# A change to a kernel

A Trainium2 kernel in raw Bass. Each change is traced through the code before it is run; then its result is given, and at the end why.

## The inputs

From the reference program:

~~~python
D_MODEL = 1024
BATCH = 1
SEQ = 512
DEPTH = 2
N_A_LAYERS = max(1, DEPTH // 2)
N_B_LAYERS = DEPTH - N_A_LAYERS
SSM_GROUP = 16
SSM_GROUPS = D_MODEL // SSM_GROUP
SSM_STATE = 64
STEP_MIN = 1e-3
STEP_MAX = 1e-1
N_HEADS = 16
QK_NOPE_DIM = 64
QK_ROPE_DIM = 32
QK_DIM = QK_NOPE_DIM + QK_ROPE_DIM
V_DIM = 64
Q_LORA_RANK = 384
KV_LORA_RANK = 256
ROPE_THETA = 10000.0
Q_BLOCK = 128
D_FF = -(-8 * D_MODEL // (3 * 256)) * 256
EPS = 1e-6
NEG_INF = -1e30
HEAD_DIM = 64
D_MIX = D_MODEL
HA = (D_MIX // 2) // (2 * HEAD_DIM)
HB = (D_MIX // 4) // HEAD_DIM
HC = (D_MIX // 4) // HEAD_DIM
WA = HA * 2 * HEAD_DIM
WB = HB * HEAD_DIM
WC = HC * HEAD_DIM
ROT_DIM = HEAD_DIM // 4
ROPE_THETA_2 = 500000.0
LN_EPS = 1e-5
SUBLN_EPS = 1e-5
DEEPNORM_ALPHA = (2 * DEPTH) ** 0.25
DEEPNORM_BETA = (8 * DEPTH) ** -0.25
SPLIT_SIZES = (WA, WA, WA, WA, WB, WB, WB, HB, WB, WC, WC, WC, WC)
VALUE_SEGMENTS = (2, 6, 11)
D_IN = sum(SPLIT_SIZES)
_drawn_inputs = setup_inputs
def setup_inputs(seed=0):
    out = dict(first_inputs(seed))
    for name, value in second_inputs(seed + 1).items():
        if name != "x":
            out[name + "_2"] = value
    return out
def setup_inputs(seed=0):
    import zlib
    import numpy as np
    out = dict(_drawn_inputs(seed))
    spreads = {}
    factors = {'mix_norm': 5.955,
     'ffn_norm': 2.876,
     'ssm_lambda_re': 8.0,
     'ssm_b_re': 3.227,
     'ssm_b_im': 3.226,
     'ssm_c_re': 3.194,
     'ssm_c_im': 3.221,
     'kv_in_norm': 8.0,
     'mla_kv_a_norm': 8.0,
     'mla_k_nope_norm': 8.0,
     'mla_k_rope_norm': 8.0,
     'mla_q_a_norm': 8.0,
     'mla_q_nope_norm': 8.0,
     'mla_q_rope_norm': 8.0,
     'ln_in_g_2': 2.726,
     'b_forget_2': 52.044,
     'lambda_q1_2': 2.934,
     'lambda_k1_2': 2.923,
     'lambda_q2_2': 8.0,
     'lambda_k2_2': 2.732,
     'subln_g_2': 8.0}
    for name, (base, spread) in spreads.items():
        noise = np.random.default_rng([zlib.crc32(name.encode()), seed]).standard_normal(out[name].shape)
        drawn = base * np.exp(spread * noise) if base else spread * noise
        out[name] = jnp.asarray(drawn.astype(out[name].dtype))
    for name, factor in factors.items():
        out[name] = (out[name] * factor).astype(out[name].dtype)
    return out
~~~

## The kernel

This version passes the check below. Parts that the changes do not touch are left out, as marked.

~~~python
import math
from contextlib import ExitStack
import numpy as np
import concourse.bass as bass
from concourse import mybir
F32 = mybir.dt.float32
F32R = mybir.dt.float32r
I32 = mybir.dt.int32
ACT = mybir.ActivationFunctionType
ALU = mybir.AluOpType
AX = mybir.AxisListType.X
P = 128
S = 512
D = 1024
KD = D // P
# ... lines 16 to 19 left out
NPAIR = NG // 2
# ... lines 21 to 23 left out
NH, DN, DR, DV = 16, 64, 32, 64
KQ, KKV = 3, 2
EPS = 1e-6
LN_EPS = 1e-5
ALPHA = 4.0 ** 0.25
# ... lines 29 to 52 left out
SM = {n: k for k, n in enumerate(
    "step lrs decay sarg carg sin cos lis t den rden am fr fi r2 r4 r8 p2r p2i p4r p4i tpool u0r u0i u1r u1i".split())}
HEAD = 64
# ... lines 56 to 61 left out
        self.eng, self.sem, self.base, self.k = eng, sem, 0, 0
# ... lines 63 to 80 left out
class Stage:
    def __init__(self, name, base, turns, pattern, rows, first_tile):
        self.name, self.base, self.turns, self.pattern = name, base, turns, pattern
        self.rows, self.first_tile = rows, first_tile
        self.n = len(pattern)
    def block(self, i, u):
        return self.base + self.n * i + u
# ... lines 88 to 92 left out
        self.nc, self.base, self.size, self.at = nc, base, size, 0
    def tensor(self, name, shape, dtype=F32):
        words = 1
        for n in shape[1:]:
            words *= n
        offset = self.base + self.at
        self.at += (words * 4 + 31) // 32 * 32
        assert self.at <= self.size, f"{name}: {self.at} of {self.size} bytes"
        return self.nc.alloc_sbuf_tensor_at(name, shape, dtype, offset=offset)
def build(nc, x_in, pos, vec, con, ssm_par, ssm_b, ssm_c, ssm_d, w_in, w_glu, w_gu0, w_dn0, w_a, w_q, w_k, w_v, w_o, w_gu1, w_dn1,
          w_p0, w_out0, w_p1, w_out1, w_bf, lam_in, out):
    stages = {}
    order = []
    at = 0
# ... lines 107 to 115 left out
        st = Stage(name, at, turns, pattern, w, first)
        stages[name] = st
# ... lines 118 to 120 left out
    tiles = {}
    n = 0
    for st in order:
        tiles[st.name] = n
        if st.name != "b" and st.name[:-1] not in ("v", "mixed"):
            n += st.turns * st.n // (3 if st.name.startswith("dn") else 1)
    KB = 1024
# ... lines 128 to 132 left out
    xT = everywhere.tensor("xT", [P, KD, S])
    raw = everywhere.tensor("raw", [P, 4, KD * P])
    wh = everywhere.tensor("wh", [P, 2, KD * P], F32R)
    wl = everywhere.tensor("wl", [P, 2, KD * P], F32R)
    vecs = everywhere.tensor("vecs", [P, NVEC])
    tiny = everywhere.tensor("tiny", [P, 64])
    xH = shared.tensor("xH", [P, KD, S], F32R)
    xL = shared.tensor("xL", [P, KD, S], F32R)
    common = Region(nc, rest[0], 24 * KB)
    R = common.tensor("R", [P, S])
    VM = Region(nc, common.base + common.at, 8 * KB).tensor("VM", [P, 2, QP, P])
    acc = common.tensor("acc", [P, S])
    sd = common.tensor("sd", [P, S])
    sq_at = common.base + common.at
    sq = common.tensor("sq", [P, 2, S])
    u_mem = Region(nc, common.base + common.at, 4 * KB)
    T = common.tensor("T", [P, 4, S])
# ... lines 150 to 155 left out
    def const(name):
        return cons[:, CON[name][0]:CON[name][1]]
# ... lines 158 to 166 left out
    def column(name, k=0):
        return vecs[:, VEC[name] + k:VEC[name] + k + 1]
# ... lines 169 to 172 left out
    par = s5.tensor("par", [P, 3, NPAIR])
    sm = s5.tensor("sm", [P, len(SM), NPAIR])
# ... lines 175 to 190 left out
    core = Region(nc, shared.base, 32 * KB)
# ... lines 192 to 260 left out
    def out_bank(layer, n):
        return banks[(tiles[f"out{layer}"] + n) % 4 if n else 7][:, :]
    def q_scale(slot):
        return -0.125 if slot < 6 else 1.0
    def value_bank(layer, half, j):
        return banks[4 + j if half else (tiles[f"out{layer}"] + j) % 4][:, :]
    def half_of(side):
# ... lines 268 to 273 stand in the diff
    u_dram = nc.dram_tensor("u_dram", (NG, GK, CH, NCH), F32, kind="Internal").ap()
    def halves(h):
        return slice(h * NS, (h + 1) * NS)
# ... lines 277 to 280 left out
    with ExitStack() as ctx:
        sems = {}
        def sem(name):
            if name not in sems:
                sems[name] = ctx.enter_context(nc.semaphore(name))
            return sems[name]
        banks = [ctx.enter_context(nc.psum_tensor(f"bank{n}", [P, S], F32)) for n in range(8)]
        w_loaded = [sem(f"w_loaded{n}") for n in range(4)]
        w_high, w_split, w_used, evicted = sem("w_high"), sem("w_split"), sem("w_used"), sem("evicted")
        high_ready, h_ready, sq_ready, x_ready = sem("high_ready"), sem("h_ready"), sem("sq_ready"), sem("x_ready")
        stat_ready, sd_ready = sem("stat_ready"), sem("sd_ready")
        block = ctx.enter_context(nc.Block())
        @block.sync
        def _(sp):
            def load(st, i, u):
                kts, k0 = st.pattern[u]
                slot = (st.base + u) % 4
                sp.wait_ge(w_split, st.block(i, u) + 1)
# ... lines 299 to 324 left out
            sp.dma_start(skip[:, :], ssm_d).then_inc(sem("mix_loaded"), 16)
            sp.dma_start(lam_par[:, :], lam_in).then_inc(sem("mix_loaded"), 16)
            sp.dma_start(wbf[:, :, :].rearrange("p a b -> p (a b)"), w_bf).then_inc(sem("mix_loaded"), 16)
# ... lines 328 to 371 left out
            for j in range(KD):
                sp.wait_ge(sem("ln_h"), 8 * 2 + j + 1)
                sp.dma_start(out[j * P:(j + 1) * P, :], xT[:, j, :]).then_inc(sem("out_written"), 16)
            sp.wait_ge(sem("out_written"), 16 * KD)
        @block.gpsimd
        def _(pool):
            step = Steps(pool, sem("pool_steps"))
            def make_v(q):
# ... lines 380 to 391 left out
                nc.gpsimd.tensor_tensor(v1, v1, t, ALU.subtract).then_inc(sem("v_ready"), 1)
            def v(name):
                return sm[:, SM[name], :]
            def cmul(outr, outi, ar, ai, br, bi, t):
                step(nc.gpsimd.tensor_tensor(outr, ar, br, ALU.mult))
                step(nc.gpsimd.tensor_tensor(t, ai, bi, ALU.mult))
                step(nc.gpsimd.tensor_tensor(outr, outr, t, ALU.subtract))
# ... lines 399 to 406 stand in the diff
            cmul(v("p2r"), v("p2i"), v("cos"), v("sin"), v("cos"), v("sin"), v("tpool"))
# ... lines 408 to 420 left out
            pool.sem_inc(sem("phases_ready"), 1)
# ... lines 422 to 427 left out
            pool.sem_inc(sem("phases_ready"), 1)
# ... lines 429 to 435 left out
            pool.sem_inc(sem("zeroed"), 1)
            for q in range(1, NQ):
                make_v(q)
            for j in range(KD):
                pool.wait_ge(sem("x_perm"), j + 1)
                nc.gpsimd.tensor_copy(xT[:, j, :].rearrange("p (c m) -> p c m", m=CH),
                                      T[:, j % 4, :].rearrange("p (m c) -> p c m", m=CH)).then_inc(x_ready, 1)
            pool.wait_ge(sem("hid_used0"), 1)
# ... lines 444 to 450 stand in the diff
                pool.memset(cq_exact[:, :].bitcast(F32), 1.0).then_inc(sem("rows_one"), 1)
# ... lines 452 to 460 left out
        def _(act):
            def ahead(st, i, u, last):
                v = u + 2
                if v >= st.n:
                    v -= st.n
                    if not last:
                        i = i + 1
                    elif st.name in following:
                        st, i = following[st.name], 0
                    else:
                        return
                split_high(st, i, v)
            def split_high(st, i, u):
                b, kts = st.block(i, u), st.pattern[u][0]
                act.wait_ge(w_loaded[(st.base + u) % 4], st.landed(i, u))
                act.wait_ge(w_used, b + 1)
                nc.scalar.activation(wh[:, (st.base + u) % 2, 0:kts * P], raw[:, (st.base + u) % 4, 0:kts * P],
                                     ACT.Copy).then_inc(w_high, 1)
            step = Steps(act, sem("act_steps"))
            def output_high(pair):
                act.wait_ge(sem("pair_out"), pair + 1)
                nc.scalar.activation(kvH[:, pair, :], banks[6][:, :], ACT.Copy).then_inc(sem("ot_high"), 1)
            def prepare(n, k, gain, hi):
                if n:
                    act.wait_ge(x_ready, 8 * (n - 1) + k + 1)
                nc.scalar.activation(hi[:, k, :], xT[:, k, :], ACT.Identity, scale=column(gain, k)).then_inc(high_ready, 1)
                if isinstance(k, int) and k >= 2 or n:
                    act.wait_ge(sem("sq_used"), 8 * n + k - 1)
                nc.scalar.activation(sq[:, k % 2, :], xT[:, k, :], ACT.Square).then_inc(sq_ready, 1)
            def deviation(n, scale, eps):
                nc.scalar.preload_act_table(ACT.Sqrt)
                act.wait_ge(stat_ready, n + 1)
                nc.scalar.activation(sd[:, :], banks[7][:, :], ACT.Sqrt, scale=scale, bias=tiny[:, eps:eps + 1]).then_inc(sd_ready, 1)
            def inverse_root(o, bank, scale, made, eps=0):
                step(nc.scalar.activation(o, bank, ACT.Ln, scale=scale, bias=tiny[0:o.shape[0], eps:eps + 1]))
                nc.scalar.activation(o, o, ACT.Exp, scale=-0.5).then_inc(made, 1)
# ... lines 497 to 505 stand in the diff
                act.wait_ge(sem(f"x_loaded{k // 2}"), 16)
                prepare(0, k, "mix0", xH)
# ... lines 508 to 514 stand in the diff
                if k == 3:
                    split_high(stages["w_in"], 0, 1)
            act.wait_ge(sem("sq_used"), KD)
            inverse_root(R[:, :], banks[7][:, :], 1.0 / D, sd_ready)
            def copy_w(q):
                for h in range(4):
# ... lines 521 to 523 left out
                    nc.scalar.activation(WM[:, h // 2, (h % 2) * 4:(h % 2) * 4 + 4, :].rearrange("p a b -> p (a b)"),
                                         banks[4 + h % 2][:, :], ACT.Copy).then_inc(sem("w_ready"), 1)
# ... lines 526 to 594 left out
            def ahead_only(name):
                st = stages[name]
                repeat(act, st.turns, lambda i, last: [ahead(st, i, u, last) for u in range(st.n)])
            def probs(H, s, j):
# ... lines 599 to 601 left out
                nc.scalar.activation(Pb[s][:, POFF[j]:POFF[j] + n], banks[j % 2][:, 0:n], ACT.Exp, scale=-1.0,
                                     bias=nmax[:, s, j:j + 1], accum_out=den[:, s, j:j + 1]).then_inc(sem("probs_ready"), 1)
# ... lines 604 to 616 left out
            def latent_root(n):
                o, scale = ((qst[0], 1.0 / (KQ * P)), (qst[1], 1.0 / (KKV * P)), (root, 1.0))[n]
# ... lines 619 to 695 left out
            for h in range(NH):
# ... lines 697 to 710 left out
                    if j == 2 and s and pair + 2 < NH // 2:
                        key_root(pair + 2)
# ... lines 713 to 749 stand in the diff
                    ahead(st, n // 4, n % 4, n >= 4)
                    act.wait_ge(w_used, st.base + n + 3)
                    slot = n if n < 4 else n + 4
                    nc.scalar.activation(qk[:, slot, :], banks[(tiles[st.name] + n) % 4][:, :], ACT.Copy, scale=q_scale(slot))\
                      .then_inc(evicted, 1)
                t = T[0:4, :, :]
                nc.scalar.preload_act_table_set("natural_log_exp_and_others")
                act.wait_ge(sem("fz_ready"), layer + 1)
                step(nc.scalar.activation(t[:, 1, :], t[:, 0, :], ACT.Abs))
                step(nc.scalar.activation(t[:, 1, :], t[:, 1, :], ACT.Exp, scale=-1.0))
                nc.scalar.activation(t[:, 1, :], t[:, 1, :], ACT.Ln, bias=1.0).then_inc(sem("fl_ready"), 1)
                st = stages[f"v{layer}"]
                for n in range(8):
                    ahead(st, n // 4, n % 4, n >= 4)
                    if n % 4 == 3:
                        half = n // 4
                        act.wait_ge(w_used, st.base + n + 3)
# ... lines 767 to 770 left out
                def least_probs(s, side):
# ... lines 772 to 776 left out
                    nc.scalar.activation(Pm[side][:, POFF[j]:POFF[j] + w], banks[side][:, 0:w], ACT.Exp, scale=-1.0,
                                         bias=least[:, j, side:side + 1], accum_out=total[:, j, side:side + 1])\
                      .then_inc(sem("shares_ready"), 1)
                def evict_mixed(u):
# ... lines 781 to 784 left out
                    nc.scalar.activation(to, banks[2 + u % 2 if u < 12 else 7][:, :], ACT.Copy,
                                         scale=q_scale(slot) if kind == "qk" else 1.0).then_inc(sem("mixed_evicted"), 1)
# ... lines 787 to 841 left out
                def stick_logs(p, u):
                    for side in range(2):
# ... lines 844 to 850 left out
                        nc.scalar.activation(l, l, ACT.Ln, bias=1.0).then_inc(sem("stick_log"), 1)
# ... lines 852 to 876 left out
                gated_high(6)
# ... lines 878 to 885 stand in the diff
            def ahead(st, i, u, last):
                v = u + 2
                if v >= st.n:
                    v -= st.n
                    if not last:
                        i = i + 1
                    elif st.name in following:
                        st, i = following[st.name], 0
                    else:
                        return
                split_low(st, i, v)
            def split_low(st, i, u):
                b, kts, s = st.block(i, u), st.pattern[u][0], (st.base + u) % 2
                dve.wait_ge(w_high, b + 1)
                nc.vector.tensor_tensor(wl[:, s, 0:kts * P], raw[:, (st.base + u) % 4, 0:kts * P],
                                        wh[:, s, 0:kts * P].bitcast(F32), ALU.subtract).then_inc(w_split, 1)
            def prepare(n, k, gain, hi, lo, made=None):
                dve.wait_ge(high_ready, (8 * n + k + 1) if made is None else made)
                nc.vector.scalar_tensor_tensor(lo[:, k, :], xT[:, k, :], column(gain, k), hi[:, k, :].bitcast(F32),
                                               ALU.mult, ALU.subtract).then_inc(h_ready, 1)
# ... lines 906 to 920 left out
            dve.sem_inc(w_split, 4)
            dve.sem_inc(stat_ready, 1)
            dve.sem_inc(evicted, 4)
            dve.sem_inc(sem("glu_used"), 2)
            for name, n in (("q_used", 1), ("kv_used", 1), ("probs_ready", 2), ("transposed", 8)):
                dve.sem_inc(sem(name), n)
            step(nc.vector.memset(tiny[:, :], 0.0))
            step(nc.vector.memset(tiny[:, 0:1], EPS))
            nc.vector.memset(tiny[:, 1:2], LN_EPS).then_inc(sem("tiny_ready"), 1)
# ... lines 930 to 933 left out
            def cmul(outr, outi, ar, ai, br, bi, t):
# ... lines 935 to 939 left out
                tt(outi, outi, t, ALU.add)
            def reduced(o, angle, phase, t):
                step(nc.vector.tensor_scalar(t, angle, phase, 1 / TWO_PI, ALU.add, ALU.mult))
                step(nc.vector.tensor_scalar(t, t, ROUND, ROUND, ALU.add, ALU.subtract))
                step(nc.vector.scalar_tensor_tensor(o, t, -PI_A, angle, ALU.mult, ALU.add))
                step(nc.vector.scalar_tensor_tensor(o, t, -PI_B, o, ALU.mult, ALU.add))
                step(nc.vector.scalar_tensor_tensor(o, t, -PI_C, o, ALU.mult, ALU.add))
# ... lines 947 to 953 stand in the diff
            step(reduced(v("sarg"), v("lis"), 0.0, v("t")))
            reduced(v("carg"), v("lis"), math.pi / 2, v("t")).then_inc(sem("angle_ready"), 1)
            def denominator():
                tt(v("den"), lr, lr, ALU.mult)
                tt(v("t"), li, li, ALU.mult)
# ... lines 959 to 966 stand in the diff
                tt(ai, v("decay"), v("sin"), ALU.mult)
                step(nc.vector.tensor_scalar(v("am"), ar, -1.0, None, ALU.add))
                tt(fr, v("am"), lr, ALU.mult)
                tt(v("t"), ai, li, ALU.mult)
                tt(fr, fr, v("t"), ALU.add)
# ... lines 972 to 1068 left out
                    dve.wait_ge(sem("mix_loaded"), 48)
# ... lines 1070 to 1194 left out
            def normalise(tiles_of):
                for n in tiles_of:
                    dve.wait_ge(sem("latroot_ready"), 1 if n < KQ else 2 if n < 5 else 3)
                    gain = column("q_a", n) if n < KQ else column("kv_a", n - KQ) if n < 5 else column("k_rope")
                    scale = qst[0] if n < KQ else qst[1] if n < 5 else root
# ... lines 1200 to 1225 left out
            scale = 1.0 / math.sqrt(DN + DR)
# ... lines 1227 to 1293 left out
            def add_to_x(name, after):
                st = stages[name]
                blocks = 3 if name.startswith("dn") else 1
                for j in range(KD):
                    for b in range(blocks):
                        ahead(st, j // 4, j % 4 * blocks + b, j >= 4)
                    dve.wait_ge(w_used, st.block(j // 4, j % 4 * blocks + blocks - 1) + 3)
                    step(nc.vector.tensor_tensor(xT[:, j, :], bank(st, j % 4), xT[:, j, :], ALU.add))
# ... lines 1302 to 1341 stand in the diff
                dve.wait_ge(h_ready, 56 + 16 * m)
# ... lines 1343 to 1349 stand in the diff
                def rope(n):
                    if n == 0:
# ... lines 1352 to 1354 left out
                    step(nc.vector.tensor_tensor(sd[:, :], banks[4 + n % 2][:, :], rope_sin, ALU.mult))
                    step(nc.vector.tensor_tensor(tile, tile, rope_cos, ALU.mult))
                    nc.vector.tensor_tensor(tile, tile, sd[:, :], ALU.add).then_inc(sem("roped"), 1)
# ... lines 1358 to 1363 left out
                def forget_rows():
# ... lines 1365 to 1370 left out
                    for n in range(2):
# ... lines 1372 to 1374 left out
                        ins = nc.vector.tensor_tensor(fg_low[n][:, :, :], whole, fg_high[:, :, :].bitcast(F32), ALU.subtract)
                        if n == 0:
                            step(ins)
                    ins.then_inc(sem("fg_ready"), 1)
# ... lines 1379 to 1385 stand in the diff
                    if n == 0:
# ... lines 1387 to 1389 left out
                    if n % 4 == 3:
                        half = n // 4
                        dve.wait_ge(w_used, st.base + n + 3)
# ... lines 1393 to 1473 left out
                gate(6)
# ... lines 1475 to 1488 stand in the diff
                s, (kts, k0) = (st.base + u) % 2, st.pattern[u]
                pe.wait_ge(w_split, st.block(i, u) + 5)
                for kt in range(kts):
                    k = kt + (k0 if st.name.startswith("dn") else 0)
                    if tile_ready:
                        pe.wait_ge(h_ready, tile_ready + kt)
                    w = slice(kt * P, (kt + 1) * P)
                    nc.tensor.matmul(bank, wh[:, s, w], hi[:, k, :], start=first and kt == 0, stop=False)
                    nc.tensor.matmul(bank, wh[:, s, w], lo[:, k, :], start=False, stop=False)
                    ins = nc.tensor.matmul(bank, wl[:, s, w], hi[:, k, :], start=False, stop=last and kt == kts - 1)
                ins.then_inc(w_used, 1)
            def project(name, hi, lo, tile_ready=None, after_first=None):
                st = stages[name]
                def turn(i, first=False):
                    for u in range(st.n):
                        pe.wait_ge(evicted, tiles[name] + st.n * i + u + 1)
                        product(st, i, u, hi, lo, banks[(tiles[name] + u) % 4][:, :],
                                tile_ready=tile_ready if first and u == 0 else None)
# ... lines 1507 to 1513 left out
            def statistic(n):
                pe.wait_ge(acc_from, 8 * n + 8)
                nc.tensor.matmul(banks[7][:, :], const("ones"), acc[:, :], start=True, stop=True).then_inc(stat_ready, 1)
# ... lines 1517 to 1635 left out
            for u in range(2, st.n):
                pe.wait_ge(evicted, tiles["w_glu"] + u + 1)
                product(st, 0, u, zH, zL, banks[(tiles["w_glu"] + u) % 4][:, :])
            def glu_turn(i, last):
                for u in range(st.n):
# ... lines 1641 to 1646 stand in the diff
                st = stages[name]
                def turn(i, last):
                    for u in range(st.n):
                        kts, k0 = st.pattern[u]
                        pe.wait_ge(sem("hid_split"), KF * layer + k0 + kts)
                        tile = tiles[name] + u // 3
# ... lines 1653 to 1658 stand in the diff
                pair, s = h // 2, h % 2
                if j == 0:
# ... lines 1661 to 1817 left out
                    if h == NH - 1 and j % 2:
                        output_part(1, range(j - 1, j + 1))
# ... lines 1820 to 1847 stand in the diff
                    if n >= 2:
                        pe.wait_ge(sem("roped"), 8 * layer + n - 1)
                    nc.tensor.matmul(banks[4 + n % 2][:, :], const("rotate"), qk[:, n if n < 4 else n + 4, :], start=True, stop=True)\
# ... lines 1851 to 1860 stand in the diff
                    half, s = n // 4, (st.base + n) % 2
                    pe.wait_ge(w_split, st.base + n + 5)
                    for kt in range(2):
                        k = n % 4 * 2 + kt
                        w = slice(kt * S, (kt + 1) * S)
                        for j in range(QT):
                            if k == 0 and half == 0:
                                pe.wait_ge(evicted, tiles[f"out{layer}"] + j + 1)
                            if k == 0 and j == 0 and half:
                                pe.wait_ge(sem("roped"), 8 * layer + 8)
                                pe.wait_ge(sem("fz_ready"), layer + 1)
# ... lines 1872 to 1876 left out
                    ins.then_inc(w_used, 1)
# ... lines 1878 to 1924 left out
                def weigh(m):
# ... lines 1926 to 1932 left out
                    for k in range(QT):
# ... lines 1934 to 1937 left out
                        for side in range(2):
                            at = S + (2 * (m - 4) + side) * HEAD
# ... lines 1940 to 1946 left out
                    nc.tensor.matmul(banks[7][:, :], const("ones"), sq[:, h % 2, :], start=True, stop=True).then_inc(sem("pair_stat"), 1)
# ... lines 1948 to 1993 left out
                def stick_out(p):
                    pe.wait_ge(sem("stick_weights"), 12 * layer + 6 * p + 6)
                    pe.wait_ge(sem("gated"), 8 * layer + 6 + p)
                    for k in range(QT):
                        for side in range(2):
                            at = 768 + (2 * p + side) * HEAD
# ... lines 2000 to 2034 left out
                def output_part(u, ks):
                    s, o = (st.base + u) % 2, out_bank(layer, u)
                    if ks[0] == 0:
                        pe.wait_ge(w_split, st.base + u + 5)
                        pe.wait_ge(sem("mixed_evicted"), 16 * layer + 16)
                    for k in ks:
                        w = slice(k * P, (k + 1) * P)
                        pe.wait_ge(h_ready, 57 + 16 * layer + k)
# ... lines 2043 to 2045 left out
                    if ks[-1] == KD - 1:
                        ins.then_inc(w_used, 1)
# ... lines 2048 to 2051 left out
                output_part(0, range(7, KD))
                output_part(1, range(4, KD))
# ... lines 2054 to 2059 stand in the diff
    return np.ascontiguousarray(w.reshape(k // P, P, n // P, P).transpose(2, 1, 0, 3).reshape(n, k))
def _pairs_of(w):
# ... lines 2062 to 2103 left out
def kernel(**inputs):
# ... lines 2105 to 2135 left out
    par = np.stack([_states(a) for a in (g["ssm_lambda_re"][0], g["ssm_lambda_im"][0], log_step)], 1).reshape(P, -1)
# ... lines 2137 to 2179 left out
~~~

## The check

Each version is built for the chip and then run in the instruction-level simulator with its race detector on. The run must end, and the outputs must be finite and agree with the reference within bounds. A version can fail by a data race, a semaphore race, a deadlock, NaN or inf, wrong values, a read of memory that it has not written, or a refusal by the build. The simulator fills memory that was never written with NaN and refuses most reads of bytes that still belong to an earlier tile.

## Change 1, to the kernel above

~~~diff
--- before.py
+++ after.py
@@ -268,6 +268,11 @@
         return slice(side * HEAD, (side + 1) * HEAD)
     lam_par = common.tensor("lam_par", [HEAD, 8])
     wbf = common.tensor("wbf", [P, 2, KD * 4])
+    wbfH = common.tensor("wbfH", [P, 2, KD * 4], F32R)
+    wbfL = common.tensor("wbfL", [P, 2, KD * 4], F32R)
+    CENTRED = (0, 1, 3, 2, 4, 5, 6, 7)
+    square_sum = T[:, 0, :]
+    squares = (sq[:, 0, :], sq[:, 1, :], T[:, 1, :], T[:, 2, :])
     lat = Oall[:, :, :].rearrange("p a b -> p (a b)")
     def latent(n):
         return lat[:, n * S:(n + 1) * S]
@@ -399,8 +404,8 @@
                 step(nc.gpsimd.tensor_tensor(outi, ar, bi, ALU.mult))
                 step(nc.gpsimd.tensor_tensor(t, ai, br, ALU.mult))
                 step(nc.gpsimd.tensor_tensor(outi, outi, t, ALU.add))
-            pool.wait_ge(sem("decay_ready"), 1)
-            pool.wait_ge(sem("sin_ready"), 1)
+            pool.wait_ge(sem("factors_ready"), 2)
+            pool.wait_ge(sem("factors_ready"), 3)
             for a, b in (("r2", "decay"), ("r4", "r2"), ("r8", "r4")):
                 step(nc.gpsimd.tensor_tensor(v(a), v(b), v(b), ALU.mult))
             pool.sem_inc(sem("phases_ready"), 1)
@@ -444,7 +449,7 @@
             pool.dma_start(posI[:, :], pos.to_broadcast([P, S])).then_inc(sem("pos_loaded"), 16)
             pool.dma_start(means[:, :], con[:, CON["mean_even"][0]:CON["fold"][1]]).then_inc(sem("means_loaded"), 16)
             for layer in range(2):
-                pool.wait_ge(sem("ln_mean"), layer + 1)
+                pool.wait_ge(sem("ln_delta"), layer + 1)
                 for to, name in ((rope_cos, "cosA"), (rope_sin, "sinA")):
                     pool.dma_start(to, con[:, CON[name][0]:CON[name][1]]).then_inc(sem("rope_loaded"), 16)
                 pool.wait_ge(sem("fg_ready"), layer + 1)
@@ -497,9 +502,9 @@
             nc.scalar.preload_act_table_set("natural_log_exp_and_others")
             act.wait_ge(sem("tiny_ready"), 1)
             act.wait_ge(sem("par_loaded"), 16)
-            nc.scalar.activation(sm[:, SM["step"], :], par[:, 2, :], ACT.Exp).then_inc(sem("step_ready"), 1)
+            nc.scalar.activation(sm[:, SM["step"], :], par[:, 2, :], ACT.Exp).then_inc(sem("factors_ready"), 1)
             act.wait_ge(sem("lrs_ready"), 1)
-            nc.scalar.activation(sm[:, SM["decay"], :], sm[:, SM["lrs"], :], ACT.Exp).then_inc(sem("decay_ready"), 1)
+            nc.scalar.activation(sm[:, SM["decay"], :], sm[:, SM["lrs"], :], ACT.Exp).then_inc(sem("factors_ready"), 1)
             nc.scalar.preload_act_table(ACT.Sin)
             act.wait_ge(sem("vecs_loaded"), 16)
             for k in range(KD):
@@ -508,7 +513,7 @@
                 if k == 0:
                     act.wait_ge(sem("angle_ready"), 1)
                     nc.scalar.activation(sm[:, SM["sin"]:SM["sin"] + 2, :], sm[:, SM["sarg"]:SM["sarg"] + 2, :], ACT.Sin)\
-                      .then_inc(sem("sin_ready"), 1)
+                      .then_inc(sem("factors_ready"), 1)
                     nc.scalar.preload_act_table_set("natural_log_exp_and_others")
                 if k == 1:
                     split_high(stages["w_in"], 0, 0)
@@ -713,37 +718,52 @@
                 if pair and s == 0:
                     output_high(pair - 1)
             output_high(NH // 2 - 1)
+            act.wait_ge(sem("mix_loaded"), 48)
+            nc.scalar.activation(wbfH[:, :, :], wbf[:, :, :], ACT.Copy).then_inc(sem("small_ready"), 1)
             act.wait_ge(sem("lam_sums"), 1)
-            nc.scalar.activation(tiny[:, 8:12], banks[7][:, 0:4], ACT.Exp).then_inc(sem("lam_exp"), 1)
+            nc.scalar.activation(tiny[:, 8:12], banks[7][:, 0:4], ACT.Exp).then_inc(sem("small_ready"), 1)
             st = stages["w_o"]
             for j in range(KD):
                 ahead(st, j // 4, j % 4, j >= 4)
                 prepare(3, j, "ffn1", xH)
             feed_forward(1, 3)
-            ahead_only("dn1")
-            def layer_norm(m, last=False):
+            def layer_norm(m, name, last=False):
+                st = stages[name]
+                blocks = 3 if name.startswith("dn") else 1
                 nc.scalar.preload_act_table_set("natural_log_exp_and_others")
-                act.wait_ge(sem("ln_mean_made"), m + 1)
-                nc.scalar.activation(sd[:, :], banks[7][:, :], ACT.Copy, scale=1.0 / D).then_inc(sem("ln_mean"), 1)
-                for k in range(KD):
-                    act.wait_ge(sem("ln_centred"), 8 * m + k + 1)
-                    if m or k >= 2:
-                        act.wait_ge(sem("ln_sq_used"), 8 * m + k - 1)
-                    nc.scalar.activation(sq[:, k % 2, :], xT[:, k, :], ACT.Square).then_inc(sem("ln_sq"), 1)
-                act.wait_ge(sem("ln_sq_used"), 8 * m + 8)
-                inverse_root(R[:, :], banks[7][:, :], 1.0 / D, sem("ln_root"), eps=1)
+                def centred_square(n):
+                    at = CENTRED.index(n)
+                    act.wait_ge(sem("ln_centred"), 8 * m + at + 1)
+                    if at >= 4:
+                        act.wait_ge(sem("ln_sq_used"), 7 * m + at - 3)
+                    nc.scalar.activation(squares[at % 4], xT[:, n, :], ACT.Square).then_inc(sem("ln_sq"), 1)
+                for n in range(KD):
+                    for b in range(blocks):
+                        if n < KD - 1 or b < blocks - 1:
+                            ahead(st, n // 4, n % 4 * blocks + b, n >= 4)
+                    if n == 2:
+                        act.wait_ge(sem("ln_part"), m + 1)
+                        nc.scalar.activation(sd[:, :], banks[7][:, :], ACT.Copy, scale=1.0 / (2 * P)).then_inc(sem("ln_mean"), 1)
+                    for k in {3: (0, 1, 3), 4: (2, 4), 5: (5,), 6: (6,), 7: (7,)}.get(n, ()):
+                        centred_square(k)
+                act.wait_ge(sem("ln_delta"), m + 1)
+                nc.scalar.activation(sd[:, :], banks[7][:, :], ACT.Square, scale=1.0 / D).then_inc(sem("ln_delta_square"), 1)
+                act.wait_ge(sem("ln_variance"), m + 1)
+                inverse_root(R[:, :], sd[:, :], 1.0, sem("ln_root"), eps=1)
                 shift = ("ln_in_b", "ln_b0", "ln_b1")[m]
                 for k in range(KD):
                     act.wait_ge(sem("ln_scaled"), 8 * m + k + 1)
                     if last:
                         nc.scalar.activation(xT[:, k, :], xT[:, k, :], ACT.Identity, bias=column(shift, k)).then_inc(sem("ln_h"), 1)
-                    else:
-                        nc.scalar.activation(xH[:, k, :], xT[:, k, :], ACT.Identity, bias=column(shift, k)).then_inc(sem("ln_high"), 1)
+                        continue
+                    nc.scalar.activation(xH[:, k, :], xT[:, k, :], ACT.Identity, bias=column(shift, k)).then_inc(sem("ln_high"), 1)
+                    if k == 4:
+                        ahead(st, 1, 4 * blocks - 1, True)
             def evict(st, i, u, to, func=ACT.Copy):
                 ahead(st, i, u, i == st.turns - 1)
                 act.wait_ge(w_used, st.block(i, u) + 3)
                 return nc.scalar.activation(to, banks[(tiles[st.name] + u) % 4][:, :], func)
-            layer_norm(0)
+            layer_norm(0, "dn1")
             for layer in range(2):
                 st = stages[f"qk{layer}"]
                 for n in range(8):
@@ -878,8 +898,7 @@
                 stick_weights(1, 1)
                 stick_weights(1, 2)
                 gated_high(7)
-                ahead_only(f"out{layer}")
-                layer_norm(layer + 1, layer == 1)
+                layer_norm(layer + 1, f"out{layer}", layer == 1)
         @block.vector
         def _(dve):
             step = Steps(dve, sem("dve_steps"))
@@ -947,7 +966,7 @@
                 step(nc.vector.tensor_scalar(o, o, phase, PI_IN, ALU.add, ALU.min))
                 return nc.vector.tensor_scalar(o, o, -PI_IN, None, ALU.max)
             dve.wait_ge(sem("par_loaded"), 16)
-            dve.wait_ge(sem("step_ready"), 1)
+            dve.wait_ge(sem("factors_ready"), 1)
             lr, li = par[:, 0, :], par[:, 1, :]
             nc.vector.tensor_tensor(v("lrs"), lr, v("step"), ALU.mult).then_inc(sem("lrs_ready"), 1)
             tt(v("lis"), li, v("step"), ALU.mult)
@@ -959,8 +978,8 @@
                 tt(v("den"), v("den"), v("t"), ALU.add)
                 step(nc.vector.reciprocal(v("rden"), v("den")))
             def input_gain():
-                dve.wait_ge(sem("decay_ready"), 1)
-                dve.wait_ge(sem("sin_ready"), 1)
+                dve.wait_ge(sem("factors_ready"), 2)
+                dve.wait_ge(sem("factors_ready"), 3)
                 ar, ai = pw[:, 0, 0, :], pw[:, 1, 0, :]
                 fr, fi = pf[:, 0, 0, :], pf[:, 1, 0, :]
                 tt(ar, v("decay"), v("cos"), ALU.mult)
@@ -1302,40 +1321,104 @@
                     dve.sem_inc(evicted, 1)
                     dve.sem_inc(x_ready, 1)
                     after(j)
-            def sum_x(k):
-                if k == 0:
-                    step(nc.vector.tensor_copy(acc[:, :], xT[:, 0, :]))
-                else:
-                    step(nc.vector.tensor_tensor(acc[:, :], acc[:, :], xT[:, k, :], ALU.add))
-                if k == KD - 1:
-                    dve.sem_inc(sem("ln_sum"), 1)
             output_low(NH // 2 - 1)
             dve.wait_ge(sem("mix_loaded"), 48)
-            nc.vector.tensor_tensor(tiny[0:HEAD, 4:8], lam_par[:, 0:4], lam_par[:, 4:8], ALU.mult).then_inc(sem("lam_products"), 1)
+            nc.vector.tensor_tensor(tiny[0:HEAD, 4:8], lam_par[:, 0:4], lam_par[:, 4:8], ALU.mult).then_inc(sem("small_split"), 1)
+            dve.wait_ge(sem("small_ready"), 1)
+            nc.vector.tensor_tensor(wbfL[:, :, :], wbf[:, :, :], wbfH[:, :, :].bitcast(F32), ALU.subtract).then_inc(sem("small_split"), 1)
             add_to_x("w_o", lambda j: prepare(3, j, "ffn1", xH, xL))
-            dve.wait_ge(sem("lam_exp"), 1)
+            dve.wait_ge(sem("small_ready"), 2)
             for layer in range(2):
                 e = 8 + 2 * layer
                 step(nc.vector.tensor_tensor(tiny[:, 20 + layer:21 + layer], tiny[:, e + 1:e + 2], tiny[:, e:e + 1], ALU.subtract))
                 step(nc.vector.tensor_scalar(tiny[:, 20 + layer:21 + layer], tiny[:, 20 + layer:21 + layer], -LAM_INIT[layer], None, ALU.add))
                 step(nc.vector.tensor_scalar(tiny[:, 22 + layer:23 + layer], column(f"subln{layer}"), 1.0 - LAM_INIT[layer], None, ALU.mult))
             feed_forward(1, 3)
-            add_to_x("dn1", sum_x)
-            def layer_norm(m, last=False):
+            def layer_norm(m, name, bank_of, last=False):
                 gain, shift = (("ln_in_g", "ln_g0", "ln_g1")[m], ("ln_in_b", "ln_b0", "ln_b1")[m])
+                st = stages[name]
+                blocks = 3 if name.startswith("dn") else 1
+                def block_ahead(n, b):
+                    ahead(st, n // 4, n % 4 * blocks + b, n >= 4)
+                def centred(ins):
+                    ins.then_inc(sem("ln_centred"), 1)
+                    dve.wait_ge(sem("ln_centred"), 8 * m + CENTRED.index(made) + 1)
+                def add_square(n):
+                    at = CENTRED.index(n)
+                    dve.wait_ge(sem("ln_sq"), 8 * m + at + 1)
+                    if at == 0:
+                        ins = nc.vector.tensor_copy(square_sum, squares[0])
+                    else:
+                        ins = nc.vector.tensor_tensor(square_sum, square_sum, squares[at % 4], ALU.add)
+                    ins.then_inc(sem("ln_sq_used"), 1)
+                    dve.wait_ge(sem("ln_sq_used"), 7 * m + at + 1)
+                for n in range(KD):
+                    x = xT[:, n, :]
+                    if n == 3:
+                        dve.wait_ge(sem("ln_mean"), m + 1)
+                        for made in range(2):
+                            centred(nc.vector.tensor_tensor(xT[:, made, :], xT[:, made, :], sd[:, :], ALU.subtract))
+                        step(nc.vector.tensor_tensor(acc[:, :], xT[:, 0, :], xT[:, 1, :], ALU.add))
+                    if n == 4:
+                        made = 2
+                        centred(nc.vector.tensor_tensor(xT[:, 2, :], xT[:, 2, :], sd[:, :], ALU.subtract))
+                        step(nc.vector.tensor_tensor(acc[:, :], acc[:, :], xT[:, 2, :], ALU.add))
+                    if n >= 3:
+                        if name.startswith("dn"):
+                            step(nc.vector.tensor_tensor(x, x, sd[:, :], ALU.subtract))
+                        else:
+                            step(nc.vector.scalar_tensor_tensor(x, x, ALPHA, sd[:, :], ALU.mult, ALU.subtract))
+                    if n >= 4:
+                        step(nc.vector.tensor_tensor(acc[:, :], acc[:, :], xT[:, n - 1, :], ALU.add))
+                    for k in {4: (0, 1), 5: (3, 2, 4), 6: (5,), 7: (6,)}.get(n, ()):
+                        add_square(k)
+                    if n == KD - 1:
+                        dve.sem_inc(sem("ln_sum"), 1)
+                    for b in range(blocks - 1):
+                        block_ahead(n, b)
+                    dve.wait_ge(w_used, st.block(n // 4, n % 4 * blocks + blocks - 1) + 3)
+                    if n >= 3 or name.startswith("dn"):
+                        ins = nc.vector.tensor_tensor(x, x, bank_of(n), ALU.add)
+                    else:
+                        ins = nc.vector.scalar_tensor_tensor(x, x, ALPHA, bank_of(n), ALU.mult, ALU.add)
+                    if n >= 3:
+                        made = n
+                        centred(ins)
+                    else:
+                        step(ins)
+                    dve.sem_inc(evicted, 1)
+                    if n == 1:
+                        step(nc.vector.tensor_tensor(acc[:, :], xT[:, 0, :], xT[:, 1, :], ALU.add))
+                        dve.sem_inc(sem("ln_sum"), 1)
+                    if n < KD - 1:
+                        block_ahead(n, blocks - 1)
+                def level(k):
+                    nc.vector.scalar_tensor_tensor(xT[:, k, :], banks[7][:, :], -1.0 / D, xT[:, k, :], ALU.mult, ALU.add)\
+                      .then_inc(sem("ln_level"), 1)
+                def scale(k):
+                    dve.wait_ge(sem("ln_level"), 8 * m + k + 1)
+                    nc.vector.scalar_tensor_tensor(xT[:, k, :], xT[:, k, :], column(gain, k), R[:, :], ALU.mult, ALU.mult)\
+                      .then_inc(sem("ln_scaled"), 1)
                 def low(k):
                     dve.wait_ge(sem("ln_high"), 8 * m + k + 1)
                     nc.vector.scalar_tensor_tensor(xL[:, k, :], xT[:, k, :], column(shift, k), xH[:, k, :].bitcast(F32),
                                                    ALU.add, ALU.subtract).then_inc(h_ready, 1)
-                dve.wait_ge(sem("ln_mean"), m + 1)
-                for k in range(KD):
-                    nc.vector.tensor_tensor(xT[:, k, :], xT[:, k, :], sd[:, :], ALU.subtract).then_inc(sem("ln_centred"), 1)
+                dve.wait_ge(sem("ln_delta_square"), m + 1)
+                level(0)
+                level(1)
+                dve.wait_ge(sem("ln_stat"), m + 1)
+                nc.vector.scalar_tensor_tensor(sd[:, :], banks[6][:, :], 1.0 / D, sd[:, :], ALU.mult, ALU.subtract).then_inc(sem("ln_variance"), 1)
+                level(2)
+                level(3)
                 dve.wait_ge(sem("ln_root"), m + 1)
                 for k in range(KD):
-                    nc.vector.scalar_tensor_tensor(xT[:, k, :], xT[:, k, :], column(gain, k), R[:, :], ALU.mult, ALU.mult)\
-                      .then_inc(sem("ln_scaled"), 1)
+                    scale(k)
+                    if k + 4 < KD:
+                        level(k + 4)
                     if k and not last:
                         low(k - 1)
+                    if k == 5 and not last:
+                        block_ahead(KD - 1, blocks - 1)
                 if last:
                     return
                 low(KD - 1)
@@ -1343,7 +1426,7 @@
                 for k in range(KD):
                     nc.vector.tensor_scalar(xT[:, k, :], xT[:, k, :], column(shift, k), None, ALU.add).then_inc(sem("ln_h"), 1)
                 dve.wait_ge(sem("ln_h"), 8 * m + 8)
-            layer_norm(0)
+            layer_norm(0, "dn1", lambda n: banks[(tiles["dn1"] + n) % 4][:, :])
             for layer in range(2):
                 lam, sub_gain = tiny[:, 20 + layer:21 + layer], tiny[:, 22 + layer:23 + layer]
                 st = stages[f"qk{layer}"]
@@ -1379,7 +1462,7 @@
                     dve.wait_ge(sem("fg_ready"), layer + 1)
                 dve.wait_ge(sem("bf_ready"), layer + 1)
                 bias = vecs[0:4, VEC[f"bf{layer}"]:VEC[f"bf{layer}"] + 1]
-                nc.vector.tensor_scalar(t[:, 0, :], banks[7][0:4, :], bias, None, ALU.add).then_inc(sem("fz_ready"), 1)
+                nc.vector.tensor_scalar(t[:, 0, :], banks[6][0:4, :], bias, None, ALU.add).then_inc(sem("fz_ready"), 1)
                 st = stages[f"v{layer}"]
                 for n in range(8):
                     ahead(st, n // 4, n % 4, n >= 4)
@@ -1475,14 +1558,7 @@
                 gated_low(6)
                 gate(7)
                 gated_low(7)
-                st = stages[f"out{layer}"]
-                for n in range(KD):
-                    ahead(st, n // 4, n % 4, n >= 4)
-                    dve.wait_ge(w_used, st.base + n + 3)
-                    step(nc.vector.scalar_tensor_tensor(xT[:, n, :], xT[:, n, :], ALPHA, out_bank(layer, n), ALU.mult, ALU.add))
-                    dve.sem_inc(evicted, 1)
-                    sum_x(n)
-                layer_norm(layer + 1, layer == 1)
+                layer_norm(layer + 1, f"out{layer}", lambda n: out_bank(layer, n), layer == 1)
         @block.tensor
         def _(pe):
             def product(st, i, u, hi, lo, bank, first=True, last=True, tile_ready=None):
@@ -1641,6 +1717,9 @@
                     pe.wait_ge(evicted, tiles["w_glu"] + st.n * (i + 1) + u + 1)
                     product(st, i + 1, u, zH, zL, banks[(tiles["w_glu"] + u) % 4][:, :])
             repeat(pe, st.turns - 1, glu_turn)
+            def part_mean(m):
+                pe.wait_ge(sem("ln_sum"), 2 * m + 1)
+                nc.tensor.matmul(banks[7][:, :], const("ones"), acc[:, :], start=True, stop=True).then_inc(sem("ln_part"), 1)
             def feed_forward(layer, n, h):
                 project(f"gu{layer}", xH, xL, h, lambda: statistic(n))
                 name = f"dn{layer}"
@@ -1653,6 +1732,8 @@
                         if u % 3 == 0:
                             pe.wait_ge(evicted, tiles[name] + 4 * i + u // 3 + 1)
                         product(st, i, u, hidH, hidL, banks[tile % 4][:, :], first=u % 3 == 0, last=u % 3 == 2)
+                        if layer and i == 0 and u == 8:
+                            part_mean(0)
                 repeat(pe, st.turns, turn)
             feed_forward(0, 1, 17)
             def scores(h, j):
@@ -1820,28 +1901,23 @@
             weigh(NH // 2 - 1, range(QT))
             output_part(0, range(6, KD))
             output_part(1, range(4, KD))
-            pe.wait_ge(sem("lam_products"), 1)
+            pe.wait_ge(sem("small_split"), 1)
             nc.tensor.matmul(banks[7][:, 0:4], const("ones")[0:HEAD, :], tiny[0:HEAD, 4:8], start=True, stop=True).then_inc(sem("lam_sums"), 1)
             for u in range(2, KD):
                 pe.wait_ge(evicted, tiles["w_o"] + u + 1)
                 product(st_o, u // 4, u % 4, kvH, kvL, banks[(tiles["w_o"] + u) % 4][:, :])
-            pe.wait_ge(sem("lam_exp"), 1)
+            pe.wait_ge(sem("small_ready"), 2)
             feed_forward(1, 3, 41)
             def layer_norm(m):
-                pe.wait_ge(sem("ln_sum"), m + 1)
-                nc.tensor.matmul(banks[7][:, :], const("ones"), acc[:, :], start=True, stop=True).then_inc(sem("ln_mean_made"), 1)
-                pe.wait_ge(sem("ln_mean"), m + 1)
-                for k in range(KD):
-                    pe.wait_ge(sem("ln_sq"), 8 * m + k + 1)
-                    nc.tensor.matmul(banks[7][:, :], const("ones"), sq[:, k % 2, :], start=k == 0, stop=k == KD - 1)\
-                      .then_inc(sem("ln_sq_used"), 1)
+                pe.wait_ge(sem("ln_sum"), 2 * m + 2)
+                nc.tensor.matmul(banks[7][:, :], const("ones"), acc[:, :], start=True, stop=False)
+                pe.wait_ge(sem("ln_centred"), 8 * m + 8)
+                nc.tensor.matmul(banks[7][:, :], const("ones"), xT[:, KD - 1, :], start=False, stop=True).then_inc(sem("ln_delta"), 1)
+                nc.tensor.matmul(banks[6][:, :], const("ones"), square_sum, start=True, stop=False)
+                pe.wait_ge(sem("ln_sq"), 8 * m + 8)
+                nc.tensor.matmul(banks[6][:, :], const("ones"), squares[3], start=False, stop=True).then_inc(sem("ln_stat"), 1)
             layer_norm(0)
             for layer in range(2):
-                def forget_columns():
-                    pe.wait_ge(sem("ln_h"), 8 * layer + 8)
-                    for k in range(KD):
-                        ins = nc.tensor.matmul(banks[7][0:4, :], wbf[:, layer, k * 4:(k + 1) * 4], xT[:, k, :], start=k == 0, stop=k == KD - 1)
-                    ins.then_inc(sem("bf_ready"), 1)
                 st = stages[f"qk{layer}"]
                 def rotate(n):
                     pe.wait_ge(evicted, tiles[f"qk{layer}"] + n + 5)
@@ -1851,10 +1927,26 @@
                       .then_inc(sem("rotated"), 1)
                 for n in range(8):
                     pe.wait_ge(evicted, tiles[st.name] + n + 1)
-                    product(st, n // 4, n % 4, xH, xL, banks[(tiles[st.name] + n) % 4][:, :], tile_ready=None if n else 49 + 16 * layer)
+                    o = banks[(tiles[st.name] + n) % 4][:, :]
                     if n == 0:
-                        forget_columns()
+                        s = st.base % 2
+                        pe.wait_ge(w_split, st.base + 5)
+                        pe.wait_ge(sem("small_split"), 2)
+                        for k in range(KD):
+                            pe.wait_ge(h_ready, 49 + 16 * layer + k)
+                            w, c = slice(k * P, (k + 1) * P), slice(4 * k, 4 * k + 4)
+                            nc.tensor.matmul(o, wh[:, s, w], xH[:, k, :], start=k == 0, stop=False)
+                            nc.tensor.matmul(o, wh[:, s, w], xL[:, k, :], start=False, stop=False)
+                            ins = nc.tensor.matmul(o, wl[:, s, w], xH[:, k, :], start=False, stop=k == KD - 1)
+                            if k == KD - 1:
+                                ins.then_inc(w_used, 1)
+                            nc.tensor.matmul(banks[6][0:4, :], wbfH[:, layer, c], xH[:, k, :], start=k == 0, stop=False)
+                            nc.tensor.matmul(banks[6][0:4, :], wbfH[:, layer, c], xL[:, k, :], start=False, stop=False)
+                            ins = nc.tensor.matmul(banks[6][0:4, :], wbfL[:, layer, c], xH[:, k, :], start=False, stop=k == KD - 1)
+                        ins.then_inc(sem("bf_ready"), 1)
                     else:
+                        product(st, n // 4, n % 4, xH, xL, o)
+                    if n:
                         rotate(n - 1)
                 st = stages[f"v{layer}"]
                 for n in range(8):
@@ -2054,6 +2146,8 @@
                 for u in range(2, KD):
                     pe.wait_ge(evicted, tiles[st.name] + u + 1)
                     product(st, u // 4, u % 4, gH, gL, out_bank(layer, u))
+                    if u == 2:
+                        part_mean(layer + 1)
                 layer_norm(layer + 1)
 def _tiles(w):
     k, n = w.shape
~~~

### Trace

1. Hunks in order.
 - Adds SBUF `wbfH`, `wbfL`; names `CENTRED`, `square_sum` (T[0]), `squares` (sq0, sq1, T1, T2).
 - Pool waits `factors_ready` 2 and 3; the rope DMA waits `ln_delta`.
 - ACT: `factors_ready` replaces step/decay/sin semaphores; `wbfH` copy and lambda Exp increment `small_ready`; layer_norm absorbs the weight aheads, a partial mean, squares, delta square, root.
 - DVE: `small_split`; layer_norm absorbs the evictions of dn1/out; centring, `add_square`, `level`, `scale`, deferred ahead; forget bias reads bank 6.
 - PE: `part_mean` in dn1 and out; layer_norm uses banks 7 and 6; forget columns use split operands into bank 6, fused with the first qk block.

2. `factors_ready`: can a wait be met by the wrong increment? All three come from ACT, a strict FIFO: step Exp gives 1, decay Exp 2, Sin 3. The decay Exp waits `lrs_ready`, which DVE gives after seeing 1. Value 2 can only mean step and decay. Pool and `input_gain` wait 2 then 3. Sound.

3. Small operands. ACT waits `mix_loaded` 48 (three DMAs of 16), writes `wbfH`, `small_ready` 1. DVE: lambda products give `small_split` 1, then the wait on `small_ready` 1, then `wbfL` gives 2. PE waits 1, issues `lam_sums`; ACT Exp gives `small_ready` 2. ACT's copy follows `output_high(7)`, which needs only `pair_out`, so no cycle. PE waits `small_split` 2 before reading wbfH/wbfL. Growth is 512 bytes per partition; visible `common` tensors sum to about 18.7 KB of 24 KB, other allocations in it are left out.

4. Weight aheads. `ahead(u)` splits block u+2 and needs `w_used` >= block(u)+3, so block u must be used. dn1 has 24 blocks, 12 per turn. PE finishes u=8 then `part_mean(0)` waits `ln_sum` 1. DVE gives that after n=1, needing block 5 only. ACT at n=2 has run aheads 6..8 and waits `ln_part` 1. DVE n=3 waits `ln_mean` 1. PE's next block 9 was split by ahead(7), issued by DVE before its n=2 wait; block 10 by ahead(8) after n=2; block 11 by ahead(9) after the mean. No cycle. In `out`, `part_mean` follows u=2; DVE's n=1 needs only block 1, from `output_part(1, ...)`.

5. Is the last ahead lost? n=7, b=1 of dn1 gives v=12-12=0, the next stage's block 0. The skipped one is `ahead(st, 1, 4 * blocks - 1, True)`: v=1. ACT does it after ln_high(4); DVE at k=5 after low(4), which waits that same ln_high. DVE then waits `w_high`, next on ACT. For out, 4*1-1=3, v=1, matching. out1 has no successor shown as needed, and the `last` branch skips both sides.

6. Does `turn` see a Python integer in `i == 0 and u == 8`? `repeat` is left out; if it made a register of i, this Python test of i would not work. The printed lines do not show it; this is a residual risk.

7. Centring order. DVE increments: n=3 tiles 0,1 (values 1,2), tile 3 (3), n=4 tile 2 (4), then 4..7 (5..8). `CENTRED.index` gives 0,1,2 for tile 3, 3 for tile 2, then 4..7. `made` is set before each call. Matches. The RAW waits on the own semaphore precede the acc adds.

8. Squares. ACT order 0,1,3 | 2,4 | 5 | 6 | 7 has slots 0,1,2,3,0,1,2,3. For at=4 the wait is `7 * m + 1`; at=7 waits 7m+4. DVE adds seven: (0,1) at n=4, (3,2,4) at n=5, 5 at n=6, 6 at n=7. At n=5 DVE needs ln_sq 8m+5, whose tile 4 was centred at the end of n=4, and ACT's aheads for n=4 need only used blocks. At n=7 ACT has finished n=6 work for the same reason. No deadlock. The eighth, slot 3, is read by PE after `ln_sq` 8m+8.

9. Is `square_sum` final when PE reads it? `add_square(6)` waits for itself, and only then is `ln_sum` incremented at n=7. PE waits 2m+2. Closed. acc then holds tiles 0..6; PE adds xT[7] after `ln_centred` 8m+8. Rewriting acc at n=3 follows `ln_mean`, which follows `ln_part`, so part_mean's read is over.

10. Arithmetic. Partial mean is over 256 rows, scale 1/(2P). For out, n<3 gives ALPHA*x+bank, mean taken off later; n>=3 gives ALPHA*x-sd, then the bank. delta = bank7/D; `level` subtracts it; variance = bank6/D - delta squared. Correct algebra, with small shift so little cancellation. The `sd` overwrite by Square follows ln_delta, after DVE's last use of the mean.

11. PSUM. Bank 7 is out_bank 0: DVE reads it at n=0 before ln_sum 2m+1. ACT's Square read ends before `level(0)` through `ln_delta_square`. level(7) reads bank 7 beside scale(3); PE's next bank 7 write is the value half, gated by `roped`. Bank 6: DVE variance read precedes low(0), hence h_ready 49+16*layer, before the forget matmul. The value half writes bank 6 after `fz_ready`, DVE's read. Each DVE instruction has one PSUM tensor input, as allowed by the Trainium skill's PSUM Partial Sum Buffer page.

12. xT hazards. level(k) writes tiles ACT squared; ACT's in-order queue puts the squares before ln_delta_square. PE's xT[7] read precedes ln_delta. scale(k) waits ln_level; four levels lead, level(k+4) follows scale(k). low(k-1) waits ln_high, itself after ln_scaled.

13. T as squares: at dn1 the first square needs all of turn 0, hence every hidden tile split. In out, gated tiles come earlier. Where rope_cos and rope_sin live is left out, so an overlap with T[2] cannot be excluded; the DMA waits `ln_delta`, after all products.

14. Removed waits: `x_ready` from dn1 had readers only up to prepare(3); forget's `ln_h` wait is replaced by h_ready per k, and xH, xL include the shift. SP's ln_h 17.. is still fed by 16 plus the last norm. First qk product gives `w_used` once, at k=7.

15. Weighing: no fault follows from the printed lines. The riskiest access is PE's read of `square_sum`, closed by the `ln_sum` increment after add_square(6). Remaining doubts are the unseen `repeat` and rope placement. The forecast is a pass.

Verdict before the run: it passes the check (chance of passing: 77 in 100).

### Result

The version passed the check. It also gave the right result on a Trainium2 chip.

## Why change 1 passed

A near version failed with a data race:

~~~text
PsumBankConflict: PSUM bank conflict (core 0): Activation READ(bank7) and the earlier DVE READ(bank7) both use PSUM bank 7, partitions 0-31, and nothing orders them: the earlier instruction is DVE instruction #956 and engine Activation is only synchronized with DVE instructions through #954.
[cut]
~~~

From that version to this one:

~~~diff
--- before.py
+++ after.py
@@ -1404,8 +1404,7 @@
                     nc.vector.scalar_tensor_tensor(xL[:, k, :], xT[:, k, :], column(shift, k), xH[:, k, :].bitcast(F32),
                                                    ALU.add, ALU.subtract).then_inc(h_ready, 1)
-                dve.wait_ge(sem("ln_delta"), m + 1)
+                dve.wait_ge(sem("ln_delta_square"), m + 1)
                 level(0)
                 level(1)
-                dve.wait_ge(sem("ln_delta_square"), m + 1)
                 dve.wait_ge(sem("ln_stat"), m + 1)
                 nc.vector.scalar_tensor_tensor(sd[:, :], banks[6][:, :], 1.0 / D, sd[:, :], ALU.mult, ALU.subtract).then_inc(sem("ln_variance"), 1)
~~~

The tightest place is PSUM bank 7 after `ln_delta`. Two engines want it at once: ACT runs `nc.scalar.activation(sd[:, :], banks[7][:, :], ACT.Square, scale=1.0 / D)`, and DVE runs `level(0)` and `level(1)`, each reading `banks[7][:, :]`.

The near version released both engines by `ln_delta` and made DVE wait for `ln_delta_square` only after the two levels, so nothing ordered the reads. Its message names exactly such a pair, Activation READ(bank7) against an earlier DVE READ(bank7). DVE instruction #956 is likely one of those two levels, since the printed part of the message does not give the source line.

In this version `dve.wait_ge(sem("ln_delta_square"), m + 1)` stands before `level(0)`, and the increment sits on the Square itself, so ACT's read is complete before the first of DVE's level reads. ACT does not read bank 7 again in that norm, because `inverse_root` takes `sd[:, :]`.

The rule comes from the message and from the skill's PSUM page: two engines on one bank and quadrant collide, reads against reads included, and the page has ScalarE read with VectorE read measured as an error on trn2. The same wait also orders DVE's variance write of `sd` after the Square's write.

The trace in hindsight. Step 11 decided it: "ACT's Square read ends before `level(0)` through `ln_delta_square`" names the wait whose later place made the near version fail. Recounted and holding: blocks 9, 10 and 11 split by aheads 7, 8 and 9; the `CENTRED` order; the waits 7m+1 and 7m+4. Step 15 ranked PE's read of `square_sum` as riskiest, though the near run failed on bank 7. Steps 3, 6 and 13 rested on left-out lines: the other allocations in `common`, `repeat`, and the place of `rope_cos` and `rope_sin`. The pass settles these for this build and the check's inputs; step 14's account of the `x_ready` readers also leaned on unprinted code.

To carry over. When a change lets a second engine read a PSUM bank and quadrant that another engine also reads, check that one read is ordered complete before the other, for example by a wait on its completion increment; a shared wait on the producing matmul orders neither read against the other.
